# A change to a kernel

A Trainium2 kernel in Tile. Each change is traced through the code before it is run; then its result is given, and at the end why.

## The inputs

From the reference program:

~~~python
D_MODEL = 2048
BATCH = 1
SEQ = 256
DEPTH = 2
N_A_LAYERS = DEPTH // 2
N_B_LAYERS = DEPTH - N_A_LAYERS
N_META = 16
D_FF = 4 * D_MODEL
GDN_HEAD_DIM = 128
GDN_QK_HEADS = D_MODEL // 128
GDN_V_HEADS = 2 * GDN_QK_HEADS
GDN_QK_DIM = GDN_QK_HEADS * GDN_HEAD_DIM
GDN_V_DIM = GDN_V_HEADS * GDN_HEAD_DIM
GDN_CONV_DIM = 2 * GDN_QK_DIM + GDN_V_DIM
GDN_IN_DIM = GDN_CONV_DIM + GDN_V_DIM + 2 * GDN_V_HEADS
GDN_CONV_K = 4
CHUNK = 64
DIFF_HEADS = D_MODEL // 256
DIFF_QK_DIM = 128
DIFF_V_DIM = 2 * DIFF_QK_DIM
DIFF_Q_DIM = DIFF_HEADS * 2 * DIFF_QK_DIM
DIFF_KV_DIM = DIFF_Q_DIM + DIFF_HEADS * DIFF_V_DIM
ROT_DIM = DIFF_QK_DIM // 4
ROPE_THETA = 500000.0
Q_BLOCK = 128
EPS = 1e-6
kernel_name = 'yoco_gdn_diffattn_hybrid'
_drawn_inputs = setup_inputs
def setup_inputs(seed: int = 0) -> dict:
    key = jax.random.key(seed)
    ks = jax.random.split(key, 17)
    f32 = jnp.float32
    def dense(k, shape, fan_in):
        return jax.random.normal(k, shape, f32) * fan_in ** -0.5
    def gain(k, shape):
        return 1.0 + 0.05 * jax.random.normal(k, shape, f32)
    x = jax.random.normal(ks[0], (BATCH, SEQ, D_MODEL), f32)
    meta_tokens = jax.random.normal(ks[1], (N_META, D_MODEL), f32)
    norm_gains = gain(ks[2], (DEPTH, 4, D_MODEL))
    mlp_w_up = dense(ks[3], (DEPTH, D_MODEL, D_FF), D_MODEL)
    mlp_w_down = dense(ks[4], (DEPTH, D_FF, D_MODEL), D_FF)
    gdn_w_in = dense(ks[5], (N_A_LAYERS, D_MODEL, GDN_IN_DIM), D_MODEL)
    gdn_conv_w = dense(ks[6], (N_A_LAYERS, GDN_CONV_K, GDN_CONV_DIM), GDN_CONV_K)
    gdn_a_log = jnp.log(jax.random.uniform(ks[7], (N_A_LAYERS, GDN_V_HEADS), f32, 1.0, 16.0))
    dt = jnp.exp(jax.random.uniform(ks[8], (N_A_LAYERS, GDN_V_HEADS), f32,
                                    math.log(1e-3), math.log(1e-1)))
    gdn_dt_bias = dt + jnp.log(-jnp.expm1(-dt))
    gdn_o_norm = gain(ks[9], (N_A_LAYERS, GDN_HEAD_DIM))
    gdn_w_out = dense(ks[10], (N_A_LAYERS, GDN_V_DIM, D_MODEL), GDN_V_DIM)
    kv_norm = gain(ks[11], (D_MODEL,))
    w_kv = dense(ks[12], (D_MODEL, DIFF_KV_DIM), D_MODEL)
    diff_w_q = dense(ks[13], (N_B_LAYERS, D_MODEL, DIFF_Q_DIM), D_MODEL)
    diff_lambda = 0.1 * jax.random.normal(ks[14], (N_B_LAYERS, 4, DIFF_QK_DIM), f32)
    diff_subln = gain(ks[15], (N_B_LAYERS, DIFF_V_DIM))
    diff_w_o = dense(ks[16], (N_B_LAYERS, DIFF_HEADS * DIFF_V_DIM, D_MODEL), DIFF_HEADS * DIFF_V_DIM)
    return {'x': x, 'meta_tokens': meta_tokens, 'norm_gains': norm_gains,
            'mlp_w_up': mlp_w_up, 'mlp_w_down': mlp_w_down,
            'gdn_w_in': gdn_w_in, 'gdn_conv_w': gdn_conv_w, 'gdn_a_log': gdn_a_log,
            'gdn_dt_bias': gdn_dt_bias, 'gdn_o_norm': gdn_o_norm, 'gdn_w_out': gdn_w_out,
            'kv_norm': kv_norm, 'w_kv': w_kv, 'diff_w_q': diff_w_q, 'diff_lambda': diff_lambda,
            'diff_subln': diff_subln, 'diff_w_o': diff_w_o}
def setup_inputs(seed=0):
    import zlib
    import numpy as np
    out = dict(_drawn_inputs(seed))
    spreads = {}
    factors = {'diff_lambda': 14.21}
    for name, (base, spread) in spreads.items():
        noise = np.random.default_rng([zlib.crc32(name.encode()), seed]).standard_normal(out[name].shape)
        drawn = base * np.exp(spread * noise) if base else spread * noise
        out[name] = __import__('jax').numpy.asarray(drawn.astype(out[name].dtype))
    for name, factor in factors.items():
        out[name] = (out[name] * factor).astype(out[name].dtype)
    return out
~~~

## The kernel

This version passes the check below. Parts that the changes do not touch are left out, as marked.

~~~python
import heapq
import math
from contextlib import ExitStack
import concourse.bass as bass
import concourse.tile as tile
from concourse import mybir
from concourse._compat import with_exitstack
from concourse.masks import make_identity
F32 = mybir.dt.float32
F32R = mybir.dt.float32r
I32 = mybir.dt.int32
AF = mybir.ActivationFunctionType
ALU = mybir.AluOpType
AX = mybir.AxisListType
P = 128
D = 2048
KT = D // P
HD = D // 2
NM = 16
SEQ = 256
L = SEQ + NM
EPS = 1e-6
CH = [(0, 128), (128, 128), (256, 16)]
NB = 8
PSM, PSC, PSK = 4, 2, 2
HB = 4
LAG = 2
G1 = 9
GB = 4
TQ = HB * NM
HOLD = 1
QGAP = 3.0
EARLY = 3
NSQ = 2
OUTS = (2, 4, 6, 8, 10, 12, 14, 16)
WARM_OUT = {2: 1, 6: 3, 10: 3}
ONDVE_OUT = (0, 4, 8, 12, 15)
ONPE_OUT = (2, 6, 10, 14)
RING = 1
PRE = 12, KT - 2, KT - 2, KT - 1
GATES = 12.0, 8.0
SLACKST = 7.0
LEAD, CALM = 3, 5
SPLIT_AFTER = (9, 13), (15, 15)
GROUPS = (0, 2, 4, 8, 12, 16)
GROUPS_OUT = (0, 2, 4, 8, 12, 16)
EDGE, EDGE_Y, EDGE_H = 16, 384, 32
PLACE = {"x": (4, 4, 4, 0, 0), "y": (4, 0, 0, 0)}
SQ0, SQSTEP, SQEND, KVSTEP, ROWGAP = 22.5, (1.8, 1.3), (5.5, 7.0), 1.4, 4.0
ONDVE = (0, 2, 4, 6, 8, 10, 12, 14)
ASTEP = (8.0, 4.0, 7.0)
STEP7 = (2.0, 5.0, 35.0)
SLACK, UGAP, SOLVE, STEP, OTURN = 6.0, 1.2, 40.0, 3.0, 14.0
VSLACK = (6.0, 9.4, 6.6)
SQ = 2
TGAP = 2.0
WARM = (1, 5, 7)
LAMBDA_INIT = 0.8 - 0.6 * math.exp(-0.3 * 1)
NEG = -1.0e30
NOSYNC = mybir.DependencyInfo(mybir.DependencyClass.NoSync, mybir.DependencyReason.DATA)
class Flow:
    def __init__(self):
        self.now, self.n, self.heap = 0.0, 0, []
    def add(self, gen, wait=0.0):
        self.n += 1
        heapq.heappush(self.heap, (self.now + wait, self.n, gen))
        self.tick(0.0)
    def step(self):
        due, _, gen = heapq.heappop(self.heap)
        self.now = max(self.now, due)
        wait = next(gen, None)
        if wait is not None:
            self.n += 1
            heapq.heappush(self.heap, (self.now + wait, self.n, gen))
    def tick(self, dt):
        end = self.now + dt
        while self.heap and self.heap[0][0] <= end:
            self.step()
        self.now = end
    def until(self, done):
        while not done():
            self.step()
@with_exitstack
def trunk(ctx: ExitStack, tc: tile.TileContext, a):
    nc = tc.nc
    const = ctx.enter_context(tc.tile_pool(name="const", bufs=1))
    wpool = ctx.enter_context(tc.tile_pool(name="wpool", bufs=3))
    accp = ctx.enter_context(tc.tile_pool(name="accp", bufs=1))
    xpool = ctx.enter_context(tc.tile_pool(name="xpool", bufs=1))
    npool = ctx.enter_context(tc.tile_pool(name="npool", bufs=2))
    dram = ctx.enter_context(tc.tile_pool(name="dram", bufs=2, space=bass.MemoryType.DRAM))
    psm = ctx.enter_context(tc.tile_pool(name="psm", bufs=PSM, space=bass.MemoryType.PSUM))
    def rsqrt(x, tag, shape, n=P, after=None):
        y = npool.tile(shape, F32, tag=tag + "_y", name="rs_y")[:n]
        t = npool.tile(shape, F32, tag=tag + "_t", name="rs_t")[:n]
        u = npool.tile(shape, F32, tag=tag + "_u", name="rs_u")[:n]
        first = nc.vector.tensor_scalar(y.bitcast(I32), x.bitcast(I32), -0.5, 1595980000.0, ALU.mult, ALU.add)
        if after is not None:
            in_order(first, after)
        nc.vector.scalar_tensor_tensor(t, y, 0.9267013936429613, y, ALU.mult, ALU.mult)
        nc.vector.tensor_tensor(t, t, x, ALU.mult)
# ... lines 102 to 106 left out
    ring = {"held": [], "row": [], "i": 0, "pools": [wpool] * 3, "spare": [], "upper": {}}
    flow = Flow()
    halves_of, kept = {}, []
    def halves_tile(pool, tag):
        ring[tag] = ring.get(tag, -1) + 1
        o = PLACE[tag[0]][ring[tag]]
        t = pool.tile([P, 2 * KT * L + EDGE], F32R, tag=tag, name=tag)
        t = t[:, o:o + 2 * KT * L].rearrange("p (t k l) -> p t k l", t=2, k=KT)
        h, lo = t[:, 0], t[:, 1]
        halves_of[id(h)] = t
        kept.append(h)
        return h, lo
    def load_raw(src, raw=None):
        if raw is None:
            raw = wpool.tile([P, D], F32, tag="wraw", name="wraw")
        nc.sync.dma_start(raw, src)
        return raw
    def load_w(src, how=None, raw=None, slab=None):
        raw = load_raw(src, raw)
        his, los = [], []
        with tc.high_priority() if how is None else ExitStack():
            for q in range(2):
                part = raw[:, q * HD:(q + 1) * HD]
                room = ring["spare"].pop(0) if ring["spare"] else None
                if room is None:
                    pool = ring["pools"][ring["i"] % len(ring["pools"])]
                    ring["i"] += 1
                    hi = pool.tile([P, HD], F32R, tag="whi", name="whi")
                    lo = pool.tile([P, HD], F32R, tag="wlo", name="wlo")
# ... lines 136 to 139 left out
                if slab is not None:
                    in_order(upper, ring["upper"][SPLIT_AFTER[slab - LEAD][q]])
                if way == "held":
                    if ring["square"].ins.engine == upper.ins.engine:
                        in_order(upper, ring["square"])
                    ring["held"].append((lo, part, hi))
                else:
                    eng = nc.gpsimd if way == "g" else nc.vector
                    inst = eng.tensor_tensor(lo, part, hi.bitcast(F32), ALU.subtract)
                    if q == 1 and "gate" in ring:
                        in_order(inst, ring.pop("gate"))
                    if slab is not None:
                        in_order(inst, ring["lower"])
                    if way == "between":
                        in_order(inst, ring["sum"])
                        ring["between"] = inst
                his.append(hi)
                los.append(lo)
        return his, los
    def lead(src, ways, raws={}):
        return [load_w(src[i], how, raws.get(i)) for i, how in enumerate(ways)]
    def mm_ahead(slabs, xh, xl, N, name, late):
        out = [psm.tile([P, 512], F32, tag="m", name=name) for _ in slabs]
        last = warm(out[0], WARM[2], ring["psr"])
        ready, fourth, every = range(LEAD), range(LEAD, len(slabs)), range(KT)
        both = [(s, half, 0) for s in ready for half in range(2)]
        steps = (both, range(late)), (both[:-1], range(late, KT)), ([(s, 0, 0) for s in fourth], every), \
                (both[-1:], range(late, KT)), ([(s, 0, 1) for s in ready], every), \
                ([(s, half, 1 - half) for s in fourth for half in range(2)], every)
        seen = [0] * len(slabs)
        for part, ks in steps:
            for k in ks:
                q, i = divmod(k * P, HD)
                for s, half, low in part:
                    seen[s] += 1
                    one = nc.tensor.matmul(out[s][:, :N], slabs[s][half][q][:, i:i + P], (xl if low else xh)[:, k, :N],
                                           start=seen[s] == 1, stop=seen[s] == 3 * KT)
                    in_order(one, last)
                    last = one
                    flow.tick(N / 2400.0)
        ring["mm"] = last
        return out
    def mm3(ps, hi, lo, w0, xh, xl, nk, k0, N, part=slice(None), pair=True):
        both = halves_of[id(xh)] if pair and 2 * N <= 512 else None
        for k in range(nk)[part]:
            q, i = divmod((w0 + k) * P, HD)
            wh, wl = hi[q][:, i:i + P], lo[q][:, i:i + P]
            rh, rl = xh[:, k0 + k, :N], xl[:, k0 + k, :N]
            if both is not None:
                last = k == nk - 1
                if last:
                    nc.tensor.matmul(ps[:, :N], wl, rh, start=False, stop=False)
                one = nc.tensor.matmul(ps[:, :2 * N].rearrange("p (t n) -> p t n", t=2), wh, both[:, :, k0 + k, :N],
                                       start=(k == 0), stop=last)
                if not last:
                    nc.tensor.matmul(ps[:, :N], wl, rh, start=False, stop=False)
                ring["mm"] = one
            else:
                one = nc.tensor.matmul(ps[:, :N], wh, rh, start=(k == 0), stop=False)
                nc.tensor.matmul(ps[:, :N], wl, rh, start=False, stop=False)
                ring["mm"] = nc.tensor.matmul(ps[:, :N], wh, rl, start=False, stop=(k == nk - 1))
            flow.tick(3 * N / 2400.0)
    def whole(out, ps, N, pair=True, copy=None):
        if pair and 2 * N <= 512:
            (copy or nc.vector.tensor_copy)(out, ps[:, :N])
            return nc.vector.tensor_tensor(out, out, ps[:, N:2 * N], ALU.add)
        return nc.scalar.copy(out, ps[:, :N])
    def in_order(inst, last):
        tc.add_manual_dep(inst.ins, last.ins.name, NOSYNC, reason="order")
    def warm(bank, n, after):
        for _ in range(n):
            inst = nc.tensor.matmul(bank[:, 512 - P:], ident, ident, start=True, stop=True)
            in_order(inst, after)
            after = inst
        return after
    def row_tiles(name):
        return ring["rows"].tile([P, 4, L], F32, tag="rows", name=name, bufs=KT // 4)
    def row_tile(name):
        if not ring["row"]:
            t = row_tiles(name)
            ring["row"] = [t[:, i] for i in range(4)]
        return ring["row"].pop(0)
    def add_ss(ss, src, m, N, eng, bank=None, onact=False):
        if m == 0:
            ss.append(npool.tile([P, L], F32, tag="ss", name="ss", bufs=1))
            return [nc.scalar.activation(ss[0][:, :N], src, AF.Square)]
        if bank is None or m == KT - 1:
            sq = npool.tile([P, L], F32, tag="sq", name="sq", bufs=SQ)
# ... lines 228 to 231 left out
        else:
            one = nc.vector.tensor_tensor(sq[:, :N], src, src, ALU.mult)
            eng = nc.vector
        if m == KT - 1 and onact:
            return [one, nc.vector.scalar_tensor_tensor(ss[0][:, :N], ss[0][:, :N], EPS * D / P, sq[:, :N],
                                                        ALU.add, ALU.add)]
        if m == KT - 1:
            ss.append(sq)
            return [one]
        return [one, eng.tensor_tensor(ss[0][:, :N], ss[0][:, :N], sq[:, :N], ALU.add)]
    def squares(m, N, ss, acc, gi, after=None, bank=None):
        insts = add_ss(ss, acc[:, m, :N], m, N, nc.vector, bank)
        inst = insts[-1].ins
        ring["square"] = insts[0]
        if m < PRE[gi // 2]:
            nc.scalar.activation(acc[:, m, :N], acc[:, m, :N], AF.Copy, scale=gains[:, gi, m:m + 1])
        if after is not None and m > 0:
            tc.add_manual_dep(inst, after.ins.name, NOSYNC, reason="order")
    ALL, LATE = CH, CH[:2]
    def token_means(ss, at, pool, e=None, after=None, idle=None):
        n = len(at)
        pst = pool.tile([P, 512], F32, tag="s", name="pst")
        if len(ss) > 1:
            last = nc.tensor.matmul(pst[:, :n], ident, (eps if e is None else e)[:, :n], start=True, stop=False)
            if after is not None or "mm" in ring:
                in_order(last, ring["mm"] if after is None else after)
        else:
            last = ring["mm"]
        for i, part in enumerate(ss):
            if after is not None and i == len(ss) - 1:
                last = warm(idle, WARM[0], last)
            for c, (o, w) in reversed(list(enumerate(at))):
                one = nc.tensor.matmul(pst[:, c:c + 1], part[:, o + w - P:o + w], inv, start=len(ss) == 1,
                                       stop=len(ss) == 1 or (i == len(ss) - 1 and c == 0))
                in_order(one, last)
                last = one
        ring["pst"] = last
        return pst[:, :n]
    def token_rstd(x):
        return rsqrt(x, "rsn", [P, x.shape[1]], after=ring.pop("between", None))
    def new_rows(pool):
        return pool.tile([P, 512], F32, tag="s", name="psr")
    def to_rows(y, at, psr, after=None):
        if after is not None:
            after = warm(psr, WARM[1], after)
        for c, (o, w) in enumerate(at):
            ring["psr"] = one = nc.tensor.matmul(psr[:, o:o + w], y[:, c:c + 1].broadcast_to([P, P]), ident[:, P - w:],
                                                 start=True, stop=True)
            if after is not None:
                in_order(one, after)
        return psr
    def rows_copy(psr):
        r = ring["p"].tile([P, L], F32, tag="rstd", name="rstd", bufs=1)
        nc.scalar.copy(r, psr[:, :L])
        return r
    def split_scaled(hi, lo, src, g):
        nc.scalar.activation(hi, src, AF.Copy, scale=g)
        nc.vector.scalar_tensor_tensor(lo, src, g, hi.bitcast(F32), ALU.mult, ALU.subtract)
    def load_const(name, shape):
        t = const.tile(shape, F32, name=name)
        nc.sync.dma_start(t, a[name])
        return t
# ... lines 294 to 296 left out
    x0 = start.enter_context(tc.tile_pool(name="x0", bufs=1))
    v0 = start.enter_context(tc.tile_pool(name="v0", bufs=2))
    xt = x0.tile([P, KT, L], F32, name="xt")
# ... lines 300 to 302 left out
    ident = const.tile([P, P], F32, name="ident")
    make_identity(nc, ident)
    inv = const.tile([P, 1], F32, name="inv")
    nc.gpsimd.memset(inv, 1.0 / D)
    eps = const.tile([P, 5], F32, name="eps")
    nc.gpsimd.memset(eps, EPS)
    tri = const.tile([P, P], F32, name="tri")
    nc.gpsimd.memset(tri, 1.0)
    nc.gpsimd.affine_select(tri, tri, pattern=[[1, P]], base=0, channel_multiplier=-1,
                            compare_op=ALU.is_ge, fill=0.0)
    one = tri[:, P - 1:P]
    gdnc = load_const("gdnc", [P, 64, 4])
    onorm = load_const("onorm", [P, 1])
    subln = load_const("subln", [P, 2])
    abias = const.tile([P, 2, 32], F32, name="abias")
    nc.sync.dma_start(abias, a["abias"].broadcast_to([P, 2, 32]))
    xh, xl = halves_tile(xpool, "x2")
    r0 = npool.tile([P, L], F32, tag="ss", name="r0", bufs=1)
    unscaled = {}
    with tc.tile_pool(name="ps0", bufs=2, space=bass.MemoryType.PSUM) as ps0:
        ring["p"] = v0
        xg = x0.tile([P, KT, L], F32, name="xg")
        quarters = [slice(4 * i, 4 * i + 4) for i in range(4)]
        sq4 = [v0.tile([P, 4, L], F32, tag="sq4", name="sq4", bufs=4) for _ in quarters]
# ... lines 327 to 335 left out
        def plain(m, ks):
            for k in ks:
                ring["mm"] = nc.tensor.matmul(unscaled[m][:, :L], raws[m][:, k * P:(k + 1) * P], xg[:, k, :],
                                              start=(k == 0), stop=(k == KT - 1))
        for m in raws:
            unscaled[m] = psm.tile([P, 512], F32, tag="m", name="ps_in")
# ... lines 342 to 345 left out
        with tc.high_priority():
            psr = to_rows(y, ALL, new_rows(ps0))
            for i, q in enumerate(quarters):
                inst = nc.vector.tensor_tensor(xt[:, q, :], xg[:, q, :], psr[:, None, :L].broadcast_to([P, 4, L]), ALU.mult)
                if i == 2:
                    in_order(inst, ring["gate"])
                nc.scalar.copy(xh[:, q, :], xt[:, q, :])
                inst = nc.vector.tensor_tensor(xl[:, q, :], xt[:, q, :], xh[:, q, :].bitcast(F32), ALU.subtract)
                ring.setdefault("gate", inst)
            nc.scalar.copy(r0, psr[:, :L])
        plain(0, range(6, KT))
    start.close()
    nlam = const.tile([P, 1], F32, name="nlam")
    with tc.tile_pool(name="lam", bufs=1) as lp:
        lamb = lp.tile([P, 4, P], F32, name="lamb")
        nc.sync.dma_start(lamb, a["lamb"].broadcast_to([P, 4, P]))
        lt = lp.tile([P, 2, P], F32, name="lt")
        nc.vector.tensor_tensor(lt, lamb[:, 0:4:2, :], lamb[:, 1:4:2, :], ALU.mult)
        ls = lp.tile([P, 2], F32, name="ls")
# ... lines 365 to 369 left out
    new_acc = lambda: accp.tile([P, KT, L], F32, tag="acc", name="acc")
    new_room = lambda: accp.tile([P, KT * L], F32R, tag="acc", name="room")
    with ExitStack() as gctx:
        acc = gdn(gctx, tc, a, locals())
    qpool = ctx.enter_context(tc.tile_pool(name="qpool", bufs=1))
    vpool = ctx.enter_context(tc.tile_pool(name="vpool", bufs=2))
    vpool.tile([P, EDGE_H], F32, tag="edge_v", name="edge_v", bufs=1)
    ypool = ctx.enter_context(tc.tile_pool(name="ypool", bufs=1))
    gap = ctx.enter_context(tc.tile_pool(name="gap", bufs=1))
    gap.tile([P, EDGE_Y], F32, name="edge_y")
    hpool = ctx.enter_context(tc.tile_pool(name="hpool", bufs=1))
    hT = hpool.tile([P, KT, L], F32, name="hT")
    hpool.tile([P, EDGE_H], F32, name="edge_h")
    ring["p"], ring["rows"] = vpool, qpool
    pss = ctx.enter_context(tc.tile_pool(name="pss", bufs=8 - PSM, space=bass.MemoryType.PSUM))
    def new_y():
        return halves_tile(ypool, "y2")
    def wide(stack):
        pool = stack.enter_context(tc.tile_pool(name="wx", bufs=3))
        ring["pools"] = [pool, wpool]
        ring["i"] = 0
    def narrow(stack):
        ring["pools"] = [wpool] * 3
        stack.close()
    with tc.high_priority():
        for kq in range(4):
            nc.sync.dma_start(hT[:, 4 * kq:4 * kq + 4, :], a["xT"][:, 4 * kq:4 * kq + 4, :])
    def add_normed(ss, N, gi, nxt, e=None, out=None):
        with tc.high_priority():
            at = ALL if N == L else LATE
            r1 = new_rows(pss)
            y = token_rstd(token_means(ss, at, pss, e, ring["mm"], r1))
            to_rows(y, at, r1, ring["pst"])
        groups, sums = GROUPS if out is None else GROUPS_OUT, {}
        if out is not None:
            bank = new_rows(pss)
            res = xpool.tile([P, 2 * KT * L + EDGE], F32, tag="x2", name="res")
            res = res[:, :KT * N].rearrange("p (k n) -> p k n", k=KT)
            for m in ONPE_OUT:
                sums[m] = psm.tile([P, 512], F32, tag="m", name="ps_sum")[:, :N]
                in_order(nc.tensor.matmul(sums[m], ident, hT[:, m, L - N:], start=True, stop=False), ring["psr"])
        t0 = L - N
        ts = {}
        order = {}
        pre = PRE[gi // 2]
        ring["row"] = []
        def put(key, inst):
            inst = inst.ins
            if key in order:
                tc.add_manual_dep(inst, order[key].name, NOSYNC, reason="order")
            order[key] = inst
        def gained(m):
            put("a", nc.scalar.activation(acc[:, m, :N], acc[:, m, :N], AF.Copy, scale=gains[:, gi, m:m + 1]))
        def scaled(m):
            if m not in groups:
                return
            n = groups[groups.index(m) + 1] - m
            if m % 4 == 0:
                ts["tile"] = row_tiles("t_res")
            for i in range(m, m + n):
                ts[i] = ts["tile"][:, i % 4]
            put("v", nc.vector.tensor_tensor(ts["tile"][:, m % 4:m % 4 + n, :N], acc[:, m:m + n, :N],
                                             r1[:, None, :N].broadcast_to([P, n, N]), ALU.mult))
        def added(m):
            key, eng = ("v", nc.vector) if m in (ONDVE if out is None else ONDVE_OUT) else ("g", nc.gpsimd)
            h = hT[:, m, t0:]
            if m in sums:
                one = nc.tensor.matmul(sums[m], ident, ts[m][:, :N], start=False, stop=True)
                if "warm" in order:
                    in_order(one, order["warm"])
                order["warm"] = warm(bank, WARM_OUT.get(m, 0), one)
                put("a", nc.scalar.copy(res[:, m, :], sums[m]))
            else:
                put(key, eng.tensor_tensor(h if out is None else res[:, m, :], h, ts[m][:, :N], ALU.add))
            if nxt is not None:
                hi, lo, g, s0 = nxt
                if m == 0:
                    put("v", nc.vector.tensor_scalar(hi[:, m, :L - s0], hT[:, m, s0:], gains[:, g, m:m + 1], None, ALU.mult))
                else:
                    inst = ring["upper"][m] = nc.scalar.activation(hi[:, m, :L - s0], hT[:, m, s0:], AF.Copy,
                                                                   scale=gains[:, g, m:m + 1])
                    put("a", inst)
            if out is not None and m + 1 in OUTS:
                m0 = ((0,) + OUTS)[OUTS.index(m + 1)]
                nc.sync.dma_start(out[:, m0:m + 1, :], res[:, m0:m + 1, :])
        def rest(m):
            if nxt is not None:
                hi, lo, g, s0 = nxt
                inst = ring["lower"] = nc.vector.scalar_tensor_tensor(
                    lo[:, m, :L - s0], hT[:, m, s0:], gains[:, g, m:m + 1], hi[:, m, :L - s0].bitcast(F32),
                    ALU.mult, ALU.subtract)
                put("v", inst)
        for m in range(pre, KT):
            gained(m)
        held = [tuple(t[:, q * HD // 2:(q + 1) * HD // 2] for t in half) for half in ring["held"] for q in range(2)]
        ring["held"] = []
        def rest_of_weights(after=None):
            lo, part, hi = held.pop(0)
            inst = nc.vector.tensor_tensor(lo, part, hi.bitcast(F32), ALU.subtract)
            if after is not None:
                in_order(inst, after)
            put("v", inst)
        if held:
            rest_of_weights(ring["root"])
        for m in range(2 * KT):
# ... lines 475 to 479 left out
            if m == KT - 1:
                while held:
                    rest_of_weights()
        ring["last"] = order
    def stream_squares(N, then, step, adder=None):
        ss = []
        last = ring["last"]
        yield SQ0
        for m in range(KT):
            for inst in add_ss(ss, hT[:, m, L - N:], m, N, adder or nc.gpsimd, onact=True):
                if inst.ins.engine == last["a"].engine:
                    in_order(inst, ring["evicted"])
                else:
                    key = "v" if inst.ins.engine == last["v"].engine else "g"
                    tc.add_manual_dep(inst.ins, last[key].name, NOSYNC, reason="order")
# ... lines 495 to 497 left out
    def new_x():
        return halves_tile(xpool, "x2")
    def rooms(hi, lo, skip):
        hi, lo = (t[:, KT // 4:].rearrange("p k l -> p (k l)") for t in (hi, lo))
        first = KT // 4 * L + skip
        return [(hi[:, o:o + HD], lo[:, o:o + HD]) for o in (first, first + HD, skip)]
    def mlp(layer, N, xh, xl, ahead):
        at = ALL if N == L else LATE
        e = npool.tile([P, len(at)], F32, tag="eps_q2", name="eps_q2")
        NP_ = 8
        def eps_q2(ss):
            q2 = token_means(ss, at, pss)
            nc.scalar.activation(e, q2, AF.Square, scale=EPS ** 0.5)
            yield
# ... lines 512 to 514 left out
        def up(p):
            for i in range(8):
# ... lines 517 to 522 left out
                else:
# ... lines 524 to 526 left out
                    ps = psm.tile([P, 512], F32, tag="m", name="ps_up")
# ... lines 528 to 541 left out
        def down(p):
            for mq in range(8):
                hi, lo = load_w(a["w_down"][layer, p, mq])
                for j in range(2):
                    m = 2 * mq + j
                    ps = pss.tile([P, 512], F32, tag="s", name="ps_dn")
# ... lines 548 to 565 left out
    wide_raw = xpool.tile([P, 2 * KT * L + EDGE], F32, tag="x2", name="wide_raw")
# ... lines 567 to 581 left out
def gdn(ctx, tc, a, e):
    nc = tc.nc
    const, npool, dram, psm = (e[k] for k in ("const", "npool", "dram", "psm"))
    psc = ctx.enter_context(tc.tile_pool(name="psc", bufs=PSC, space=bass.MemoryType.PSUM))
    psk = ctx.enter_context(tc.tile_pool(name="psk", bufs=PSK, space=bass.MemoryType.PSUM))
    ident, one, tri, gdnc, onorm, abias = (e[k] for k in ("ident", "one", "tri", "gdnc", "onorm", "abias"))
    load_w, mm3, rsqrt, xh, xl, new_acc, ssm = (e[k] for k in ("load_w", "mm3", "rsqrt", "xh", "xl", "new_acc", "ssm"))
    squares, flow, r0 = e["squares"], e["flow"], e["r0"]
    gc = ctx.enter_context(tc.tile_pool(name="gc", bufs=1))
    unscaled = e["unscaled"]
    def proj(m):
        if m in unscaled:
            return unscaled[m]
        hi, lo = load_w(a["w_in"][m])
        ps = psm.tile([P, 512], F32, tag="m", name="ps_in")
        mm3(ps, hi, lo, 0, xh, xl, KT, 0, L)
        return ps
    gt = ctx.enter_context(tc.tile_pool(name="gt", bufs=2))
    LATE = CH[:2]
    gk = ctx.enter_context(tc.tile_pool(name="gk", bufs=4))
    def work(name):
        return gt.tile([P, HB, P], F32, tag="g1", name=name, bufs=G1)
    def gate_tile(name):
        return work(name).rearrange("p h i -> p (h i)")[:, :L]
    nat = gc.tile([P, 3, 64], F32, name="ba_nat")
    nc.vector.memset(nat[:, 2, :], 0.0)
    gnat, ngG, eG, neG, eGL, eLast = (
        gc.tile([P, 2, 3, 32] if i == 0 else [P, 3, 32], F32, name=name)
# ... lines 610 to 612 left out
    def decays(ps):
# ... lines 614 to 616 left out
        pt = psk.tile([P, 512], F32, tag="k", name="ps_ba")
# ... lines 618 to 645 left out
        pg = psk.tile([P, 512], F32, tag="k", name="ps_g")
        pgv = pg[:, 0:192].rearrange("p (k c h) -> p k c h", k=2, h=32)
        pr = psk.tile([P, 512], F32, tag="k", name="ps_gr")
# ... lines 649 to 662 left out
        G, GL = gnat[:, 0], gnat[:, 1]
# ... lines 664 to 673 left out
    G3, eG3, neG3 = (gc.tile([P, NB], F32, name=name) for name in ("G3", "eG3", "neG3"))
    beta3 = gc.tile([TQ, NB], F32, name="beta3")
    b_dram = dram.tile([NM, 32], F32, name="b_dram", bufs=1)
    g_dram = dram.tile([32, L], F32, name="g_dram", bufs=1)
    flow.add(decays(proj(96)))
    gain_h = gc.tile([P, 1], F32, name="gain_h")
    nc.vector.tensor_scalar(gain_h, onorm, 0.5, None, ALU.mult)
    DT = gc.tile([P, 2, HB, P], F32, name="DT")
    nc.vector.memset(DT, 0.0)
    DT3, R3, ov3 = (gc.tile([P, P], F32, name=name) for name in ("DT3", "R3", "ov3"))
    UA3s = [gc.tile([P, 2, TQ], F32, name="UA3%d" % i) for i in range(2)]
    for t in (DT3, R3, ov3, *UA3s):
        nc.vector.memset(t, 0.0)
    KQ3 = gc.tile([P, 2, 2 * TQ + TQ - NM], F32, name="KQ3")
    nc.vector.memset(KQ3, 0.0)
    def conv_silu(ps, m, out):
        ac = gt.tile([P, L], F32, tag="g272", name="cv_a", bufs=GB)
        x = ps
        if m in unscaled:
            x = gt.tile([P, L], F32, tag="g272", name="cv_x", bufs=GB)
# ... lines 694 to 702 left out
    def forward(na, xt):
        parts, w, n = xt.shape
        tmp = gt.tile([parts, w, n], F32, tag="fw_t", name="fw_t", bufs=1)
        for i in range(1, n):
            b = na[:, None, 0:i + 1, i].broadcast_to([parts, w, i + 1])
            nc.vector.tensor_tensor(tmp[:, :, 0:i + 1], xt[:, :, 0:i + 1], b, ALU.mult)
            nc.vector.tensor_reduce(xt[:, :, i], tmp[:, :, 0:i + 1], AX.X, ALU.add)
    def heads(t, b):
        return t[:, :, HB * b:HB * b + HB].rearrange("p c (h r) -> p c h r", r=2)
    def keys(b):
        g = {"done": False, "free": False, "laid": False, "third": False, "gates": 0, "values": 0, "chunk": 0,
             "prev": gs[-1] if gs else None}
        st = gt.tile([P, 9], F32, tag="st", name="st")
        kq = g["kq"] = gk.tile([P, 2, 2, L], F32, tag="kq", name="kq", bufs=2)
        kn = g["kn"] = gk.tile([P, 2, 2, P], F32, tag="kn", name="kn", bufs=2)
        def stats(h, t):
            yield SLACKST + (1.0 if b == 0 else 0.0)
            pk = psk.tile([P, 512], F32, tag="k", name="ps_kn")
# ... lines 721 to 724 left out
            for c, (o, n) in enumerate(LATE):
                sq = gt.tile([P, P], F32, tag="dec", name="sqk", bufs=2)
# ... lines 727 to 736 left out
    def products(b, g, st):
# ... lines 738 to 740 left out
        kc = gk.tile([P, 2, HB, NM], F32, tag="kc", name="kc", bufs=1)
# ... lines 742 to 746 left out
        pk = psk.tile([P, 512], F32, tag="k", name="ps_kn")
        nc.tensor.transpose(pk[:, :P], kc, ident)
        sq = gt.tile([P, P], F32, tag="dec", name="sqk", bufs=2)
# ... lines 750 to 752 left out
        rows = gk.tile([P, 14], F32, tag="sc_rq", name="sc_rq", bufs=2)
        rq, nk = g["rq"], g["nk"] = rows[:, 0:9], rows[:, 9:14]
        negc = gk.tile([P, 9], F32, tag="sc_nc", name="sc_nc", bufs=2)
        sup = g["sup"] = gk.tile([P, 2, 2, 2], F32, tag="sc_sup", name="sc_sup", bufs=2)
        r2 = gt.tile([P, 5], F32, tag="r2", name="r2")
# ... lines 758 to 767 left out
        gb = gt.tile([P, HB, L], F32, tag="gb", name="gb", bufs=1)
# ... lines 769 to 777 left out
        scr = dram.tile([2, HB, 8, NM, NM], F32, name="scr")
        scr3 = dram.tile([HB, NM, NM], F32, name="scr3")
        UA = g["UA"] = []
        for c, (o, n) in enumerate(CH):
            while prev and prev["chunk"] < min(c, 1):
                yield 1.0
            if c == 2:
# ... lines 785 to 788 left out
                pu = psk.tile([P, 512], F32, tag="k", name="ps_u")
                nc.tensor.matmul(pu[:, :P], kc, kc, start=True, stop=True)
                dec = gt.tile([P, P], F32, tag="dec", name="dec", bufs=2)[:TQ, :TQ]
# ... lines 792 to 799 left out
            ua = gk.tile([P, HB, 2, P], F32, tag="UA", name="UA", bufs=3)
            UA.append(ua)
            for h in range(2):
                pu = psk.tile([P, 512], F32, tag="k", name="ps_u")
                pu_v = pu[:n, 0:2 * n].rearrange("p (t i) -> p t i", t=2)
                nc.tensor.matmul(pu_v, kq[:, h, 0, o:o + n], kq[:, h, :, o:o + n], start=True, stop=True)
                for r in range(2):
                    hv = 2 * h + r
                    dec = gt.tile([P, P], F32, tag="dec", name="dec", bufs=2)
# ... lines 809 to 825 left out
    def below(ua, n):
        um = ua[:, :, 0, :].rearrange("p h (b i) -> p h b i", i=n)
        nc.gpsimd.affine_select(um, um, pattern=[[0, HB], [n, P // n], [0, n]], base=-1, channel_multiplier=-1,
                                compare_op=ALU.is_ge, fill=0.0)
    def solve(scr, scr3):
        nb = 2 * HB * 8
        na = gt.tile([nb + HB, NM, NM], F32, tag="na", name="na", bufs=1)
        xt = gt.tile([nb + HB, NM, NM], F32, tag="xt", name="xt", bufs=1)
# ... lines 834 to 840 left out
        scr2 = dram.tile([nb, NM, NM], F32, name="scr2")
        scr4 = dram.tile([HB, NM, NM], F32, name="scr4")
# ... lines 843 to 851 left out
    def values(b, g):
        nv = g["nv"] = []
        def turned(hv, vt):
# ... lines 855 to 857 left out
            if not nv:
                nv.extend(gk.tile([P, HB, P], F32, tag="nv", name="nv", bufs=2) for _ in LATE)
                nv.append(gk.tile([TQ, P], F32, tag="nv3", name="nv3", bufs=2))
            pv = psk.tile([P, 512], F32, tag="k", name="ps_v")
# ... lines 862 to 870 left out
        for hv in range(HB):
# ... lines 872 to 874 left out
            vt = gt.tile([P, L], F32, tag="vt", name="vt", bufs=2)
            conv_silu(ps, m, vt)
            if hv == 0:
                g["vc"] = gt.tile([P, HB, NM], F32, tag="vc", name="vc", bufs=2)
            nc.scalar.copy(g["vc"][:, hv], vt[:, 256:L])
            flow.add(turned(hv, vt))
    def gates(b, g):
        oT = g["oT"] = gk.tile([P, HB, L], F32, tag="oT", name="oT", bufs=LAG + 1)
        for hv in range(HB):
            ps = proj(64 + HB * b + hv)
            t = gt.tile([P, L], F32, tag="g272", name="zt", bufs=GB)
            nc.scalar.activation(t, ps[:, :L], AF.Tanh, scale=0.5)
            nc.vector.scalar_tensor_tensor(oT[:, hv], t, 1.0, ps[:, :L], ALU.add, ALU.mult)
            g["gates"] += 1
    def core(b, g):
        kq, kn, UA, nv, rq, sup = (g[k] for k in ("kq", "kn", "UA", "nv", "rq", "sup"))
        def bank(name):
            t = psc.tile([P, 512], F32, tag="c", name=name)
            return t, t.rearrange("p (h i) -> p h i", h=HB)
        def turned(c, o, n, ov):
# ... lines 895 to 897 left out
            pT = psc.tile([P, 512], F32, tag="c", name="ps_ot")
# ... lines 899 to 912 left out
        ms = gt.tile([P, 9], F32, tag="o_ms", name="o_ms")
        nc.vector.memset(ms, 1.0)
        merged = {}
        def flat(t):
            return t.rearrange("p h j -> p (h j)")
        def merge(c):
# ... lines 919 to 944 left out
            NT = work("NT")
# ... lines 946 to 950 left out
        S = None
        for c, (o, n) in enumerate(CH):
            if c == 0:
                R = nv[0]
            elif c == 1:
# ... lines 956 to 961 left out
                R = work("R")
# ... lines 963 to 967 left out
            else:
# ... lines 969 to 982 left out
                w = gt.tile([P, P], F32, tag="g3", name="w3", bufs=1)
# ... lines 984 to 991 left out
            if c < 2:
# ... lines 993 to 995 left out
                def apply(x):
                    _, pa = bank("ps_a")
                    for hv in range(HB):
                        nc.tensor.matmul(pa[:, hv], NT[:, hv], x[:, hv], start=True, stop=True)
                    return pa
# ... lines 1001 to 1026 left out
                S2 = gt.tile([P, HB, P], F32, tag="S", name="S")
# ... lines 1028 to 1033 left out
                S = S2
# ... lines 1035 to 1066 left out
    def halves(g):
# ... lines 1068 to 1070 left out
        if not kept:
            kept.append(gt.tile([P, 2 * HB * L + EDGE], F32R, tag="oh", name="ohl", bufs=1))
# ... lines 1073 to 1094 left out
    def gate_out(b, g):
# ... lines 1096 to 1099 left out
        for mq in range(4):
            hi, lo = load_w(a["w_out"][b, mq])
            for j in range(4):
                m = 4 * mq + j
                if j % 2 == 0:
                    pair = [psm.tile([P, 512], F32, tag="m", name="ps_out") for _ in range(2)]
# ... lines 1106 to 1115 left out
                        added = e["ring"]["sum"] = nc.vector.tensor_tensor(acc[:, m, :], acc[:, m, :], ps[:, :L], ALU.add)
# ... lines 1117 to 1145 left out
def attention(tc, a, e):
    nc = tc.nc
    npool, psm, pss, qpool = (e[k] for k in ("npool", "psm", "pss", "qpool"))
    ident, subln, nlam, new_y, wide, narrow, wstack = (
        e[k] for k in ("ident", "subln", "nlam", "new_y", "wide", "narrow", "wstack"))
    split_scaled, gains, hT, ring, row_tile = (e[k] for k in ("split_scaled", "gains", "hT", "ring", "row_tile"))
# ... lines 1152 to 1155 left out
    NH = 8
    W1 = NM + P
    cs = qpool.tile([32, 2, L], F32, name="cs")
    nc.sync.dma_start(cs, a["rope"])
    shuf = list(range(16, 32)) + list(range(16))
    token_means, token_rstd, to_rows, new_rows, ALL = (
        e[k] for k in ("token_means", "token_rstd", "to_rows", "new_rows", "ALL"))
    def rope(t, t0):
        n = L - t0
        sw = npool.tile([P, L], F32, tag="sq", name="sw", bufs=SQ)[0:32]
        nc.vector.stream_shuffle(sw[:, :n], t[0:32, :n], shuf)
        nc.vector.tensor_tensor(sw[:, :n], sw[:, :n], cs[:, 1, t0:], ALU.mult)
        nc.vector.tensor_tensor(t[0:32, :n], t[0:32, :n], cs[:, 0, t0:], ALU.mult)
        nc.vector.tensor_tensor(t[0:32, :n], t[0:32, :n], sw[:, :n], ALU.add)
    def project(src, xh, xl, N, slab=None):
        hi, lo = load_w(src, None if slab is None else ("v", "v"), slab=slab)
        ps = psm.tile([P, 512], F32, tag="m", name="ps_at")
        mm3(ps, hi, lo, 0, xh, xl, KT, 0, N)
        return ps
    rq = npool.tile([P, 2], F32, name="rq")
    def normed(ss):
        y = token_rstd(token_means(ss, ALL + [(NM, P)], pss))
        nc.vector.tensor_scalar(rq[:, 0:1], y[:, 3:4], P ** -0.5, None, ALU.mult)
        nc.vector.tensor_scalar(rq[:, 1:2], y[:, 2:3], P ** -0.5, None, ALU.mult)
        yield ROWGAP
        r = rows_copy(to_rows(y, ALL, new_rows(pss)))
        for k in range(KT):
            t = ring["p"].tile([P, L], F32, tag="t_kv", name="t_kv")
            nc.gpsimd.tensor_tensor(t, hT[:, k, :], r, ALU.mult)
            split_scaled(xh[:, k, :], xl[:, k, :], t, gains[:, 8, k:k + 1])
            yield KVSTEP
# ... lines 1187 to 1203 left out
    at = astack.enter_context(tc.tile_pool(name="at", bufs=2))
    mask = at.tile([P, L], F32, name="mask", bufs=1)
# ... lines 1206 to 1208 left out
    subs = at.tile([P, 2], F32, name="subs", bufs=1)
    nc.vector.tensor_scalar(subs, subln, 1.0 - LAMBDA_INIT, None, ALU.mult)
    oh, ol = new_y()
    aTs = [at.tile([P, 2, 3, P], F32R, name="aT%d" % i, bufs=1) for i in range(2)]
# ... lines 1213 to 1218 left out
    def halved(t, part, rows, src):
        nc.scalar.copy(t[:rows, 0][part], src)
        nc.vector.tensor_tensor(t[:rows, 1][part], src, t[:rows, 0][part].bitcast(F32), ALU.subtract)
    used = [0] * NH
    def head(h, kT, vn):
        yield SLACK
        for qt in range(2):
            flow.add(block(h, qt, kT, vn), qt * QGAP)
    def block(h, qt, kT, vn):
        W = W1 + P * qt
        at_ = []
        for mp in range(2):
            psc = pss.tile([P, 512], F32, tag="s", name="ps_sc")
            nc.tensor.matmul(psc[:, :W], qTs[2 * h + mp][:, qt * P:(qt + 1) * P], kT[:, mp, :W], start=True, stop=True)
            sm = at.tile([P, L], F32, tag="sm", name="sm", bufs=4)
            nc.vector.tensor_tensor(sm[:, :W], psc[:, :W], mask[:, L - W:], ALU.add)
            mx = at.tile([P, 1], F32, tag="mx", name="mx")
            nc.vector.tensor_reduce(mx, sm[:, :W], AX.X, ALU.max, negate=True)
            nc.vector.tensor_tensor(mx, mx, rq[:, qt:qt + 1], ALU.mult)
            sume = at.tile([P, 1], F32, tag="sume", name="sume")
            nc.scalar.activation(sm[:, :W], sm[:, :W], AF.Exp, scale=rq[:, qt:qt + 1], bias=mx, accum_out=sume)
            rs = at.tile([P, 1], F32, tag="rs", name="rs", bufs=4)
# ... lines 1241 to 1246 left out
        pa = pss.tile([P, 512], F32, tag="s", name="ps_at_t")
# ... lines 1248 to 1257 left out
        po = pss.tile([P, 512], F32, tag="s", name="ps_o")
# ... lines 1259 to 1263 left out
        ov = at.tile([P, 256], F32, tag="ov", name="ov")
        nc.scalar.copy(ov, po[:, :256])
        junk = at.tile([P, 256], F32, tag="junk", name="junk", bufs=1)
        ms = at.tile([P, 2], F32, tag="ms", name="ms")
# ... lines 1268 to 1272 left out
        pT = pss.tile([P, 512], F32, tag="s", name="ps_ot")
# ... lines 1274 to 1283 left out
    def turned(h, vt, vn, half):
        yield SLACK
        assert h < 2 or used[h - 2] == 2
        pv = pss.tile([P, 512], F32, tag="s", name="ps_v")
        for c, (o, n) in enumerate(CH):
            nc.tensor.transpose(pv[:n, c * P:(c + 1) * P], vt[:, o:o + n], ident)
        q = slice(half * P, (half + 1) * P)
        halved(vn, (slice(None), slice(0, 2), q), P, pv[:, 0:256].rearrange("p (c d) -> p c d", d=P))
        halved(vn, (slice(None), 2, q), NM, pv[:NM, 256:384])
    for h in range(NH):
        kT = at.tile([P, 2, L], F32, tag="kT", name="kT")
# ... lines 1295 to 1300 left out
        for half in range(2):
            ps = project(a["w_kv"][16 + 2 * h + half], xh, xl, L)
            vt = at.tile([P, L], F32, tag="vt", name="vt")
# ... lines 1304 to 1326 left out
    def product(m, part=slice(None)):
        bank = (pss, "s") if m == EARLY else (psm, "m")
        hi, lo, ps = *load_w(a["w_o"][m]), bank[0].tile([P, 512], F32, tag=bank[1], name="ps_wo")
        mm3(ps, hi, lo, 0, oh, ol, KT, 0, SEQ, part, pair=m < KT - 1)
        return hi, lo, ps
    def finish(m, opened):
        ps = opened[-1]
        ring["sum"] = whole(acc[:, m, :SEQ], ps, SEQ, m < KT - 1)
        squares(m, SEQ, ssm, acc, 5)
# ... lines 1336 to 1347 left out
def _slabs(w, kparts, per):
    import numpy as np
    K, M = w.shape
    kt = K // kparts // P
    v = w.reshape(kparts, kt, P, M // (P * per), per, P)
    return np.ascontiguousarray(v.transpose(0, 3, 2, 4, 1, 5)).reshape(kparts, M // (P * per), P, per * kt * P)
def _by_partition(v):
    import numpy as np
    v = v.reshape(v.shape[:-1] + (v.shape[-1] // P, P))
    return np.ascontiguousarray(np.moveaxis(v, -1, 0))
# ... lines 1358 to 1386 left out
def build(arrays):
    import concourse.bacc as bacc
    nc = bacc.Bacc("TRN2", target_bir_lowering=False, num_devices=1)
    args = {k: nc.dram_tensor(k, v.shape, mybir.dt.from_np(v.dtype), kind="ExternalInput").ap() for k, v in arrays.items()}
    args["out"] = nc.dram_tensor("out", (P, KT, SEQ), F32, kind="ExternalOutput").ap()
    with tile.TileContext(nc) as tc:
        trunk(tc, args)
    return nc
def kernel(**inputs):
    import numpy as np
    from concourse.bass_utils import run_bass_kernel_spmd
    arrays = layout(inputs)
    nc = build(arrays)
    r = run_bass_kernel_spmd(nc, [arrays], core_ids=[0])
    out = r.results[0]["out"]
    return np.ascontiguousarray(out.transpose(2, 1, 0)).reshape(1, SEQ, D)
~~~

## The check

Each version is built for the chip and then run in the instruction-level simulator with its race detector on. The run must end, and the outputs must be finite and agree with the reference within bounds. A version can fail by a data race, a semaphore race, a deadlock, NaN or inf, wrong values, a read of memory that it has not written, or a refusal by the build. The simulator fills memory that was never written with NaN and refuses most reads of bytes that still belong to an earlier tile. Tile gives a tile its slot at its first write; tiles of one tag take their slots in the order in which the code first writes them, while other ready work may be reordered; a deadlock over slots is found when the kernel is built. The race detector takes semaphore waits and drains, with what follows from them, as order. Queue order serves between TensorE's matmuls and transposes, except in the row-tile case below; on another engine it does not order a compute instruction's write after an earlier compute instruction's read, whatever the distance. It also counts as data races, when nothing orders them, two engines on one PSUM bank and 32-partition quadrant, reads included; two matmuls from different row tiles of one tiling mode into one bank and quadrant; and two Pool instructions in which different Q7 cores both read or both write the same 16 partitions, the cores being counted from each operand's start partition. A wait on an engine's compute instruction covers its earlier compute instructions. Most reads of SBUF or PSUM bytes last written under another tensor's name are refused, padding included.

## Change 1, to the kernel above

~~~diff
--- before.py
+++ after.py
@@ -32,10 +32,9 @@
 QGAP = 3.0
 EARLY = 3
 NSQ = 2
-OUTS = (2, 4, 6, 8, 10, 12, 14, 16)
-WARM_OUT = {2: 1, 6: 3, 10: 3}
+OUTS = (1, 3, 5, 7, 9, 11, 13, 15, 16)
 ONDVE_OUT = (0, 4, 8, 12, 15)
-ONPE_OUT = (2, 6, 10, 14)
+ONPE_OUT = (1, 2, 5, 6, 9, 10, 13, 14)
 RING = 1
 PRE = 12, KT - 2, KT - 2, KT - 1
 GATES = 12.0, 8.0
@@ -402,12 +401,14 @@
             to_rows(y, at, r1, ring["pst"])
         groups, sums = GROUPS if out is None else GROUPS_OUT, {}
         if out is not None:
-            bank = new_rows(pss)
             res = xpool.tile([P, 2 * KT * L + EDGE], F32, tag="x2", name="res")
             res = res[:, :KT * N].rearrange("p (k n) -> p k n", k=KT)
             for m in ONPE_OUT:
-                sums[m] = psm.tile([P, 512], F32, tag="m", name="ps_sum")[:, :N]
-                in_order(nc.tensor.matmul(sums[m], ident, hT[:, m, L - N:], start=True, stop=False), ring["psr"])
+                if m % 2:
+                    bank = psm.tile([P, 512], F32, tag="m", name="ps_sum")
+                    both = bank.rearrange("p (k n) -> p k n", k=2)
+                    in_order(nc.tensor.matmul(both, ident, hT[:, m:m + 2, L - N:], start=True, stop=False), ring["psr"])
+                sums[m] = both
         t0 = L - N
         ts = {}
         order = {}
@@ -434,11 +435,12 @@
             key, eng = ("v", nc.vector) if m in (ONDVE if out is None else ONDVE_OUT) else ("g", nc.gpsimd)
             h = hT[:, m, t0:]
             if m in sums:
-                one = nc.tensor.matmul(sums[m], ident, ts[m][:, :N], start=False, stop=True)
-                if "warm" in order:
-                    in_order(one, order["warm"])
-                order["warm"] = warm(bank, WARM_OUT.get(m, 0), one)
-                put("a", nc.scalar.copy(res[:, m, :], sums[m]))
+                if m % 2 == 0:
+                    one = nc.tensor.matmul(sums[m], ident, ts["tile"][:, m % 4 - 1:m % 4 + 1, :N], start=False, stop=True)
+                    if "warm" in order:
+                        in_order(one, order["warm"])
+                    order["warm"] = one
+                    put("a", nc.scalar.copy(res[:, m - 1:m + 1, :], sums[m]))
             else:
                 put(key, eng.tensor_tensor(h if out is None else res[:, m, :], h, ts[m][:, :N], ALU.add))
             if nxt is not None:
~~~

### Trace

1. The diff, hunk by hunk.
 - Constants: `OUTS` becomes nine store ends, `WARM_OUT` goes, and `ONPE_OUT` becomes four adjacent pairs (1,2), (5,6), (9,10), (13,14).
 - Setup in `add_normed`: `bank = new_rows(pss)` goes (tag "s"). Each pair gets one `psm` tile (tag "m"), viewed as [128, 2, n], opened by one matmul from `hT[:, m:m + 2, L - N:]`. `sums` of both members points at `both`.
 - `added`: odd members do nothing. Even members close the pair with a matmul from `ts["tile"][:, m % 4 - 1:m % 4 + 1, :N]`, and one ScalarE copy fills `res[:, m - 1:m + 1, :]`. The warm matmuls are gone.

2. Shapes of the PSUM view. With `out` given, the output is (P, KT, SEQ), so N = 256. `bank.rearrange("p (k n) -> p k n", k=2)` on 512 columns gives n = 256, equal to N. The output is 512 fp32, or 2048 bytes. The Trainium skill's PSUM page limits a matmul to one 2 KiB bank, which is exactly filled. The moving operand is [128, 2, 256] out of `hT`, 512 columns, at the limit of 512 that the TensorE page gives for all dtypes. Start is L - N = 16 and row pitch is 272. Both later dimensions step along the partition inside the tile: for m = 13 the rows are 13 and 14, below 16. `ident` and `hT` are both F32. Legal.

3. Does the loop bind `both` correctly? Trip m = 1: odd, allocates, opens, `sums[1] = both`. Trip m = 2: even, no allocation, `sums[2] = both`, the same view. Trip m = 5 makes the second tile; m = 13 the fourth. No trip is even before an odd one, so the name exists. Four tiles of tag "m" are needed against PSM = 4. The former code also opened four, for 2, 6, 10 and 14, so the demand on the pool is unchanged, and the demand on `pss` falls by one tile. None of the four waits for another to be released.

4. Accumulation bits. The opening matmul has `start=True`, stop False, over all 512 columns and 128 partitions. It clears the bank and sets every bit. The closing one has `start=False` over the same 512 columns, so every element adds: h + t for both members. Would some other `start=True` strike the bank between them? Each pair has its own bank. The removed `warm` wrote only to its own `bank` tile, so nothing is left that could. Closed.

5. The source of the closing matmul. `scaled` sets `ts["tile"]` at m = 0, 4, 8, 12. With `GROUPS_OUT` = (0, 2, 4, 8, 12, 16), `scaled(0)` writes planes 0:2, `scaled(2)` writes planes 2:4, and `scaled(4)` writes all four of the next tile. For m = 2 the slice is 1:3, that is plane 1 for m = 1 and plane 2 for m = 2. For m = 6, 10, 14, m % 4 = 2 gives 1:3 again. The former `ts[2]` had to exist at `added(2)`, so `scaled(2)` is issued by then. Both planes are written under this tile, and the dependency tracking covers two writers.

6. Is `ts["tile"]` still the tile of this pair when `added(m)` runs? The former code used `ts[m]`, immune to a later tile; the new one reads the current name. If `scaled(4)` ran before `added(2)`, the second tile would be read for the first pair. That happens only if `added` trails `scaled` by two or more trips. The driver loop `for m in range(2 * KT):` has its calls in the left-out lines, so the distance is not printed. With a lag of 0 or 1, `scaled(4)` comes after `added(2)`, `scaled(8)` after `added(6)`, and so on; the last pair has no successor tile. Nothing printed shows a lag, and the trip count beyond KT can serve `rest`, which is a separate function. This stays an open risk, not a finding.

7. ScalarE copy. `nc.scalar.copy(res[:, m - 1:m + 1, :], sums[m])`: destination [128, 2, 256] of `res`, source [128, 2, 256]. It reads all 512 columns, all written in step 4. The matmul writing that bank is another engine, but it writes the same tile before the copy, so a semaphore is generated for it. The next pair's matmul goes to another bank. No two engines share a bank unordered.

8. Stores. `added(m)` stores when m + 1 is in `OUTS`. m = 0: m0 = 0, store 0:1. m = 2: index 1, m0 = 1, store 1:3, just after the pair copy of planes 1 and 2. m = 4: m0 = 3, store 3:5; plane 3 comes from GpSimd and plane 4 from VectorE, since 4 is in `ONDVE_OUT`. m = 6: 5:7, the second pair. m = 14: index 7, m0 = 13, store 13:15, after its copy. m = 15: index 8, m0 = 15, store 15:16 from VectorE. The union is 0 to 15 with no gap or repeat. Would a store at an odd m have preceded its copy? No m + 1 equals 2, 6, 10 or 14, so none does.

9. Who writes every plane of `res`? 0, 4, 8, 12, 15 by VectorE; 3, 7, 11 by GpSimd, SBUF operands only; 1, 2, 5, 6, 9, 10, 13, 14 by ScalarE. That is sixteen. Skipping odd m leaves no plane out, because the even trip covers it.

10. Orders and names. `in_order(one, order["warm"])` chains TensorE instructions forward: pair 2 after pair 1. The openings follow `ring["psr"]`, which `to_rows` sets earlier. The `put("a")` chain advances with m. All edges point backwards in program order, so no cycle arises. `put` keys "v" and "g" are untouched. `bank` is no longer read within `added`, and `WARM_OUT` has no other printed use. For calls with `out` None, `sums` stays empty and the old path holds.

11. Does the removed `bank` order anything needed? It held only discarded warm products. The opening matmuls read `hT`, which the `out` path does not write because its sums go to `res`. No semaphore hangs on the removed tile.

12. Weighing. Shapes, bank limits, accumulation, store coverage and slots all close. The riskiest new access is the read of `ts["tile"][:, m % 4 - 1:m % 4 + 1, :N]`: its planes are closed by `scaled` writing `ts["tile"][:, m % 4:m % 4 + n, :N]` for groups 0 and 2 before `added(2)`. It would give wrong values only if the unseen driver lines ran `scaled` two or more trips ahead. The forecast is that the version passes, with F as the remaining possibility.

Verdict before the run: it passes the check (chance of passing: 86 in 100).

### Result

The version passed the check.

## Why change 1 passed

A near version read memory that it had not written, or went out of bounds:

~~~text
RuntimeError: Attempt to read data for sbuf tensor res_32162 (id: 3440) accessed memory that's potentially conflicting with
  - x2_24820 (line 112, id: 2643)
  - x2_25738 (line 112, id: 2760)
~~~

From that version to this one:

~~~diff
--- before.py
+++ after.py
@@ -33,5 +33,5 @@
 EARLY = 3
 NSQ = 2
-OUTS = (2, 4, 6, 8, 10, 12, 14, 16)
+OUTS = (1, 3, 5, 7, 9, 11, 13, 15, 16)
 ONDVE_OUT = (0, 4, 8, 12, 15)
 ONPE_OUT = (1, 2, 5, 6, 9, 10, 13, 14)
~~~

The easiest place to break is the store inside `added`. Odd members of `sums` now write nothing: planes m - 1 and m of `res` are filled together by `put("a", nc.scalar.copy(res[:, m - 1:m + 1, :], sums[m]))` on the even trip. A store may therefore not end on plane 1, 5, 9 or 13. `OUTS = (1, 3, 5, 7, 9, 11, 13, 15, 16)` keeps this right: the store 1:3 is issued in `added(2)`, after the copy, and likewise 5:7, 9:11 and 13:15.

The near version differs in that line alone. With `OUTS = (2, 4, 6, ...)`, `added(1)` issues `out[:, 0:2, :]` from `res[:, 0:2, :]` while plane 1 is written only in `added(2)`. A tracked dependency reaches only writes already in the code, so no wait covers the later copy. `res` takes tag "x2", whose slot held earlier `x2` tiles. The message says the read of `res_32162` met bytes of `x2_24820` and `x2_25738`; that this was the store of 0:2 is likely, since the message names no instruction. The rule, from the check and the message, is that most reads of SBUF or PSUM bytes last written under another tensor's name are refused.

The sums hold too: each pair fills one 2 KiB bank, opened with `start=True` and closed over the same 512 columns.

On a chip. No chip run of this version is shown, and a pass in the simulator leaves that open.

The trace in hindsight. The forecast was right. Step 8 decided it: it ran the store ends against the pair copies and asked whether a store at an odd m could come before its copy. Its closing words are false as written: "no m + 1 equals 2, 6, 10 or 14". For m = 1, 5, 9 and 13, m + 1 is exactly that; the true fact is that none of these four values is in `OUTS`. The conclusion stands. Step 6 rested on the left-out driver lines and left open whether `ts["tile"]` is still the pair's tile; the pass settles that the values agree in the simulator, without showing the lag. The slot count of step 3 and the removed tile of step 11 are also borne out there.

To carry over. When a change makes one instruction fill two planes on the later trip, check every store range against the trip that now writes its last plane, since a read placed earlier in the code gets no wait on a later write.
